# A change to a kernel

A Trainium2 kernel in Tile for eight cores. Each change is traced through the code before it is run; then its result is given, and at the end why.

## The inputs

From the reference program:

~~~python
D_MODEL = 1024
BATCH = 1
SEQ = 512
DEPTH = 1
N_META = 16
N_HEADS = 16
N_KV_HEADS = 4
HEAD_DIM = 64
Q_GROUP = N_HEADS // N_KV_HEADS
WINDOW = 128
BLOCK = 128
SSM_WIDTH = D_MODEL // 2
SSM_GROUP_CH = 16
SSM_GROUPS = SSM_WIDTH // SSM_GROUP_CH
SSM_STATE = 64
N_DIR = 2
DT_MIN = 1e-3
DT_MAX = 1e-1
D_FF = 2816
EPS = 1e-6
NEG = -1e30
ATTN_Q = N_HEADS * HEAD_DIM
ATTN_KV = N_KV_HEADS * HEAD_DIM
SPLITS = [ATTN_Q, ATTN_Q + ATTN_KV, ATTN_Q + 2 * ATTN_KV,
          ATTN_Q + 2 * ATTN_KV + SSM_WIDTH,
          ATTN_Q + 2 * ATTN_KV + SSM_WIDTH + D_MODEL]
IN_COLS = ATTN_Q + 2 * ATTN_KV + SSM_WIDTH + 2 * D_MODEL
kernel_name = "hybrid_s5_swa_macaron_encoder"
~~~

The reference program's inputs, by name, type and shape, before any split over the cores:

~~~text
x: bfloat16 [1, 512, 1024]
meta_tokens: bfloat16 [16, 1024]
ffn1_norm: bfloat16 [1, 1024]
ffn1_w_gate: bfloat16 [1, 1024, 2816]
ffn1_w_up: bfloat16 [1, 1024, 2816]
ffn1_w_down: bfloat16 [1, 2816, 1024]
mix_norm: bfloat16 [1, 1024]
w_in: bfloat16 [1, 1024, 4096]
ssm_lam_re: bfloat16 [1, 2, 32, 64]
ssm_lam_im: bfloat16 [1, 2, 32, 64]
ssm_log_dt: bfloat16 [1, 2, 32]
ssm_b_re: bfloat16 [1, 2, 32, 64, 16]
ssm_b_im: bfloat16 [1, 2, 32, 64, 16]
ssm_c_re: bfloat16 [1, 2, 32, 16, 64]
ssm_c_im: bfloat16 [1, 2, 32, 16, 64]
ssm_d: bfloat16 [1, 512]
ssm_w_glu: bfloat16 [1, 512, 512]
attn_sink: bfloat16 [1, 16]
w_branch_ssm: bfloat16 [1, 512, 1024]
w_branch_attn: bfloat16 [1, 1024, 1024]
w_out: bfloat16 [1, 1024, 1024]
ffn2_norm: bfloat16 [1, 1024]
ffn2_w_gate: bfloat16 [1, 1024, 2816]
ffn2_w_up: bfloat16 [1, 1024, 2816]
ffn2_w_down: bfloat16 [1, 2816, 1024]
final_norm: bfloat16 [1024]
~~~

## The kernel

This version passes the check below. Parts that the changes do not touch are left out, as marked.

~~~python
import numpy as np
from concourse import mybir
import concourse.bass as bass
AF = mybir.ActivationFunctionType
ALU = mybir.AluOpType
BF = mybir.dt.bfloat16
F32 = mybir.dt.float32
G = [list(range(8))]
ALLC = ("core_a", "core_b", "hbm")
FF = 352
FT = [(0, 128), (128, 128), (256, 96)]
EPS = 1e-6
def input_shard_spec():
    s = {}
    for n in ("ffn1", "ffn2"):
        s[n + "_w_gate"] = (None, None, ALLC)
        s[n + "_w_up"] = (None, None, ALLC)
        s[n + "_w_down"] = (None, ALLC, None)
    for n in ("ssm_lam_re", "ssm_lam_im", "ssm_log_dt", "ssm_b_re", "ssm_b_im", "ssm_c_re", "ssm_c_im"):
        s[n] = (None, None, ALLC)
    s["ssm_d"] = (None, ALLC)
    s["attn_sink"] = (None, ALLC)
    return s
# ... lines 24 to 43 left out
    def variant(rs):
        cols = []
        for r in rs:
            rel = r * 64 + np.arange(64) - 128
            d = np.abs(q - rel[None, :]).astype(np.float32)
            cols.append(np.where(d <= 128, d, np.float32(1e30)))
        return np.concatenate(cols + [np.zeros((128, 17), np.float32)], 1)
# ... lines 51 to 53 left out
def kernel(tc, ins, outs):
    nc = tc.nc
    out = outs[0]
    V, S, P, T, SP = nc.vector, nc.scalar, nc.gpsimd, nc.tensor, nc.sync
    ctab, ftab, dtab, stab = _tables()
    with tc.sbuf_pool(name="sb", bufs=1) as pool, tc.psum_pool(name="ps", bufs=1) as pp:
        region = tc.manual_schedule(engines={mybir.EngineType.PE, mybir.EngineType.Activation, mybir.EngineType.Pool, mybir.EngineType.DVE})
        region.__enter__()
        cur = [pool]
        work = [None]
        def phase(nm):
            if work[0] is not None:
                work[0].__exit__(None, None, None)
            work[0] = None
            if nm:
                work[0] = tc.sbuf_pool(name=nm, bufs=1, reuse_waits="tile")
                cur[0] = work[0].__enter__()
        phase("ph1")
        def sb(shape, dt, name, tag=None):
            return pool.tile(shape, dt, name=name, tag=tag or name)
        def sw(shape, dt, name, tag=None, bufs=1):
            return cur[0].tile(shape, dt, name=name, tag=tag or name, bufs=bufs)
        def psA(name, shape=(128, 512), dt=F32):
            return pp.tile(list(shape), dt, name=name, tag="A", bufs=4)
        def psB(name, shape=(128, 512), dt=F32):
            return pp.tile(list(shape), dt, name=name, tag="B", bufs=2)
        def psC(name, shape=(128, 512), dt=F32):
            return pp.tile(list(shape), dt, name=name, tag="C", bufs=2)
# ... lines 82 to 86 left out
        def load_x(hf):
            for rh in range(2):
                t = sw([128, 1024], BF, f"xt{hf}{rh}", tag="xt", bufs=4)
                xt[hf, rh] = t
                (S if (hf, rh) == (0, 1) else SP).dma_start(out=t[:], in_=xv[hf, 4 * rh:4 * rh + 4])
# ... lines 92 to 107 left out
        P.memset(onesm[:], 1.0 / 1024)
        def keep_warm(n):
            pw = psC("pw")
            for _ in range(n):
                T.matmul(pw[:], lhsT=ones[:], rhs=ones[:].unsqueeze(1).broadcast_to([128, 4, 128]), start=True, stop=True)
# ... lines 113 to 119 left out
        def load_small():
            for ri, ln in enumerate(("ssm_lam_re", "ssm_lam_im")):
                SP.dma_start(out=rawL[4 * ri:4 * ri + 4], in_=ins[ln][0].rearrange("d g p -> g d p"))
                yield
            for d in range(2):
                SP.dma_start(out=dtb[64 * d:64 * d + 64, :], in_=ins["ssm_log_dt"][0, d].partition_broadcast(64))
                yield
# ... lines 127 to 138 left out
        def load_cb(ri):
            cn, bn = (("ssm_c_re", "ssm_b_re"), ("ssm_c_im", "ssm_b_im"))[ri]
            P.dma_start(out=rawC[64 * ri:64 * ri + 64], in_=ins[cn][0].rearrange("d g c p -> (g c) d p"))
            for d in range(2):
                P.dma_start(out=Bt[64 * d:64 * d + 64, ri], in_=ins[bn][0, d].rearrange("g p c -> p g c"))
        load_cb(0)
        def cuts(n, k):
            e = [n * i // (2 * k) * 2 for i in range(k + 1)]
            return list(zip(e[:-1], e[1:]))
        w = {}
        def load_ffn(n, step):
            wg = sb([128, 8, FF], BF, n + "g", tag="wgate")
            wu = sb([128, 8, FF], BF, n + "u", tag="wup")
            wd = sb([128, 3, 1024], BF, n + "d", tag="wdown")
            w[n] = (wg, wu, wd)
            gsrc = ins[n + "_w_gate"][0].rearrange("(k p) n -> p k n", p=128)
            usrc = ins[n + "_w_up"][0].rearrange("(k p) n -> p k n", p=128)
            for k in range(0, 8, step):
                SP.dma_start(out=wg[:, k:k + step, :], in_=gsrc[:, k:k + step, :])
                next(small, None)
            for k in range(0, 8, step):
                SP.dma_start(out=wu[:, k:k + step, :], in_=usrc[:, k:k + step, :])
        def load_down(n):
            wd = w[n][2]
            for i, (o, m) in enumerate(FT):
                for c, e in cuts(1024, 1 if n == "ffn1" else 3):
                    SP.dma_start(out=wd[0:m, i, c:e], in_=ins[n + "_w_down"][0, o:o + m, c:e])
# ... lines 166 to 170 left out
        def pool_loads():
            load_cb(1)
            P.dma_start(out=dcol[:], in_=ins["ssm_d"][0].rearrange("(a q) -> q a", q=32))
            P.dma_start(out=g2[:], in_=ins["mix_norm"][0].rearrange("(k p) -> p k", p=128))
            P.dma_start(out=cf[:], in_=const_f[:, :])
            P.dma_start(out=sink[:], in_=ins["attn_sink"][0].partition_broadcast(128))
# ... lines 177 to 179 left out
        for hf in range(2):
# ... lines 181 to 204 left out
        def load_sq(nm, kk):
            t = (sw if nm == "w_out" else sb)([128, kk, 1024], BF, nm)
            s_ = ins[nm][0].rearrange("(k p) n -> p k n", p=128)
            for k in range(kk):
                for c, e in cuts(1024, 3):
                    SP.dma_start(out=t[:, k, c:e], in_=s_[:, k, c:e])
            return t
# ... lines 212 to 214 left out
        def copy(o, i):
            cnt[0] += 1
            if cnt[0] % 2:
                S.copy(o, i)
            else:
                V.tensor_copy(o, i)
        HX = sw([128, 2, 8, 8, 33], BF, "HX", tag="HX")
        def norm_sum(t, n, nm, use_act):
            xn = sw([128, 1024], BF, "xn" + nm, tag="xn", bufs=3)
            ss = sb([128, 1], F32, "ss" + nm)
            if use_act:
                S.activation(out=xn[0:n, :], in_=t[0:n, :], func=AF.Square, accum_out=ss[0:n, :])
            else:
                V.scalar_tensor_tensor(out=xn[0:n, :], in0=t[0:n, :], scalar=1.0, in1=t[0:n, :], op0=ALU.mult, op1=ALU.mult, accum_out=ss[0:n, :])
            return t, n, nm, xn, ss
        def norm_sum2(t, nm):
            xn = sw([128, 1024], BF, "xn" + nm, tag="xn", bufs=3)
            sa = sb([128, 1], F32, "sa" + nm)
            sc = sb([128, 1], F32, "sc" + nm)
            S.activation(out=xn[:, 0:512], in_=t[:, 0:512], func=AF.Square, accum_out=sa[:])
            V.scalar_tensor_tensor(out=xn[:, 512:1024], in0=t[:, 512:1024], scalar=1.0, in1=t[:, 512:1024], op0=ALU.mult, op1=ALU.mult, accum_out=sc[:])
            return t, nm, xn, sa, sc
        def norm_rs2(a):
            t, nm, xn, sa, sc = a
            ms = sb([128, 1], F32, "ms" + nm)
            V.tensor_scalar(out=ms[:], in0=sa[:], scalar1=1024 * EPS, scalar2=sc[:, 0:1], op0=ALU.add, op1=ALU.add)
            rs = sb([128, 1], F32, "rs" + nm)
            P.tensor_tensor(out=rs[:], in0=ms[:], in1=mhalf[:], op=ALU.pow)
            return t, 128, xn, rs
        def norm_rs(a):
            t, n, nm, xn, ss = a
            ms = sb([128, 1], F32, "ms" + nm)
            V.tensor_scalar(out=ms[0:n, :], in0=ss[0:n, :], scalar1=1.0 / 1024, scalar2=EPS, op0=ALU.mult, op1=ALU.add)
            rs = sb([128, 1], F32, "rs" + nm)
            P.tensor_tensor(out=rs[0:n, :], in0=ms[0:n, :], in1=mhalf[0:n, 0:1], op=ALU.pow)
            return t, n, xn, rs
        def norm_scale(a, k=1.0):
            t, n, xn, rs = a
            V.tensor_scalar(out=xn[0:n, :], in0=t[0:n, :], scalar1=rs[0:n, 0:1], scalar2=k, op0=ALU.mult, op1=ALU.mult)
            return xn
        xns = {}
        def x_tr(hf, rh):
            xn = xns[hf, rh]
            for kh in range(2):
                pt = psA(f"pt{hf}{rh}{kh}", (128, 4, 128), BF)
                for k in range(4):
                    T.transpose(out=pt[:, k, :], in_=xn[:, 512 * kh + 128 * k:512 * kh + 128 * k + 128], identity=ident)
                if kh == 0 or (hf, rh) == (1, 0):
                    for k in range(4):
                        kk = 4 * kh + k
                        S.activation(out=HX[:, hf, kk, 4 * rh:4 * rh + 4, 0:32], in_=pt[:, k, :].rearrange("p (r l) -> p r l", l=32), func=AF.Copy, scale=g1f[:, kk:kk + 1])
                else:
                    V.tensor_tensor(out=HX[:, hf, 4 * kh:4 * kh + 4, 4 * rh:4 * rh + 4, 0:32], in0=pt[:].rearrange("p k (r l) -> p k r l", l=32),
                                    in1=g1[:, 4 * kh:4 * kh + 4].unsqueeze(2).unsqueeze(3).broadcast_to([128, 4, 4, 32]), op=ALU.mult)
        def meta_tr():
            xn = xns["m"]
            pt = psC("ptm", (128, 8, 16), BF)
            for k in range(8):
                T.transpose(out=pt[:, k, :], in_=xn[0:16, 128 * k:128 * k + 128], identity=ident[0:16, 0:16])
            for hf in range(2):
                for k0 in (4, 0):
                    V.tensor_tensor(out=HX[:, hf, k0:k0 + 4, :, 32], in0=pt[:, k0:k0 + 4, 8 * hf:8 * hf + 8],
                                    in1=g1[:, k0:k0 + 4].unsqueeze(2).broadcast_to([128, 4, 8]), op=ALU.mult)
        def gate_up(n, hf, rhs, N, hook=lambda i, ph: None):
            wg, wu, _ = w[n]
            acts = []
            for i, (o, m) in enumerate(FT):
                pg = psA(f"pg{n}{hf}{i}")
                ks = (4, 5, 6, 7, 0, 1, 2, 3) if (i == 0 and n == "ffn1") else range(8)
                for k in ks:
                    T.matmul(pg[0:m, 0:N], lhsT=wg[:, k, o:o + m], rhs=rhs(k), start=(k == ks[0]), stop=(k == ks[7]))
                sg = pool.tile([128, 264], BF, name=f"sg{n}{hf}{i}", tag="sg", bufs=3)
                S.activation(out=sg[0:m, 0:N], in_=pg[0:m, 0:N], func=AF.Silu)
                hook(i, "g")
                pu = psA(f"pu{n}{hf}{i}")
                for k in range(8):
                    T.matmul(pu[0:m, 0:N], lhsT=wu[:, k, o:o + m], rhs=rhs(k), start=(k == 0), stop=(k == 7))
                a = pool.tile([128, 264], BF, name=f"act{n}{hf}{i}", tag="act", bufs=6)
# ... lines 293 to 313 left out
        HN = []
        def rms_T(hps, L, gcol, dst, nm):
            sq = pool.tile([128, 8, 64], BF, name="sq" + nm, tag="sq")
            S.activation(out=sq[:, :, 0:L], in_=hps, func=AF.Square)
            hg = pool.tile([128, 8, 64], F32, name="hg" + nm, tag="hg")
            V.tensor_tensor(out=hg[:, :, 0:L], in0=hps, in1=gcol[:].unsqueeze(2).broadcast_to([128, 8, L]), op=ALU.mult)
            yield
            pss = psC("pss" + nm)
            T.matmul(pss[0:L, 0:1], lhsT=onesf[0:1, 0:L], rhs=epst[:], start=True, stop=False)
            for c in range(8):
                T.matmul(pss[0:L, 0:1], lhsT=sq[:, c, 0:L], rhs=mean1[:], start=False, stop=(c == 7))
            rs = pool.tile([64, 1], F32, name="rsT" + nm, tag="rsT", bufs=2)
            ms = pool.tile([64, 1], F32, name="msT" + nm, tag="msT", bufs=2)
            V.tensor_copy(ms[0:L, :], pss[0:L, 0:1])
            P.tensor_tensor(out=rs[0:L, :], in0=ms[0:L, :], in1=mhalf[0:L, :], op=ALU.pow)
            dg = pool.tile([64, 64], F32, name="dgT" + nm, tag="dgT", bufs=2)
            P.tensor_scalar(out=dg[0:L, 0:L], in0=identf[0:L, 0:L], scalar1=rs[0:L, 0:1], scalar2=None, op0=ALU.mult)
            yield
            psr = psC("psr" + nm)
            T.matmul(psr[:, 0:L], lhsT=onesf[0:L, :], rhs=dg[0:L, 0:L], start=True, stop=True)
            V.tensor_tensor(out=dst, in0=hg[:, :, 0:L], in1=psr[:, 0:L].unsqueeze(1).broadcast_to([128, 8, L]), op=ALU.mult)
        def mid_half(hf, recv):
            ph = psC(f"ph{hf}")
            for c in range(8):
                T.matmul(ph[:, 33 * c:33 * c + 33], lhsT=xo[hf][0:33, 128 * c:128 * c + 128], rhs=ident[0:33, 0:33], start=(c == 0), stop=False)
            for r in range(8):
                T.matmul(ph[:, 0:264], lhsT=halfi, rhs=recv[:, r, :], start=False, stop=(r == 7))
            hv = ph[:, 0:264].rearrange("p (c l) -> p c l", l=33)
            if hf == 1:
                sq = sb([128, 512], BF, "sqm1", tag="sq")[:, 0:264]
                S.activation(out=sq, in_=ph[:, 0:264], func=AF.Square)
                hg = sb([128, 8, 64], F32, "hgm1", tag="hg")[:, :, 0:33]
                V.tensor_tensor(out=hg, in0=hv, in1=g2[:].unsqueeze(2).broadcast_to([128, 8, 33]), op=ALU.mult)
                pss = psC("pssm1")
                for c in range(8):
                    T.matmul(pss[:, 0:33], lhsT=onesm[:], rhs=sq[:, 33 * c:33 * c + 33], start=(c == 0), stop=(c == 7))
                rs = sb([128, 33], F32, "rsm1")
                S.activation(out=rs[:], in_=pss[:, 0:33], func=AF.Abs_reciprocal_sqrt, bias=epsv[:])
                V.tensor_tensor(out=hnO[:, hf, :, :], in0=hg, in1=rs[:].unsqueeze(1).broadcast_to([128, 8, 33]), op=ALU.mult)
                S.copy(h1T[:, :, hf, :], hv)
                with tc.collective(replica_groups=G, shared_outs=[HN[hf][:]], sems=1) as cc:
                    inc = cc.remote_dma_broadcast_einops(HN[hf][:].rearrange("p r c l -> p r (c l)"), hnO[:, hf, :, :].rearrange("p c l -> p (c l)"), remote_sem=cc.sems[0], repeat="R p f -> S p R f")
                    cc.wait_inc(cc.sems[0], inc, acquire=[HN[hf][:]])
                return
            rms = rms_T(hv, 33, g2, hnO[:, hf, :, :], f"m{hf}")
            next(rms)
            S.copy(h1T[:, :, hf, :], hv)
            yield
            next(rms)
            yield
            next(rms, None)
            with tc.collective(replica_groups=G, shared_outs=[HN[hf][:]], sems=1) as cc:
                inc = cc.remote_dma_broadcast_einops(HN[hf][:].rearrange("p r c l -> p r (c l)"), hnO[:, hf, :, :].rearrange("p c l -> p (c l)"), remote_sem=cc.sems[0], repeat="R p f -> S p R f")
                cc.wait_inc(cc.sems[0], inc, acquire=[HN[hf][:]])
        KT = sb([128, 8, 64], BF, "KT")
        VT = sb([128, 8, 64], BF, "VT")
        VMt = sb([128, 16], BF, "VMt")
        KM = sb([128, 17], BF, "KM")
        P.memset(KM[:, 16:17], 0.0)
        QT = sb([128, 8, 64], BF, "QT")
        Um = sb([128, 2, 2, 4, 33], BF, "Um")
        def proj_u(hf):
            pu = psA(f"pU{hf}")
            for gp in range(2):
                for k in range(8):
                    for s4 in range(4):
                        T.matmul(pu[32 * s4:32 * s4 + 32, 64 * gp:64 * gp + 64], lhsT=wuu[:, k, 32 * gp:32 * gp + 32],
                                 rhs=HN[hf][:, :, k, s4:32:4], start=(k == 0), stop=(k == 7), tile_position=(0, 32 * s4))
            for m in range(2):
                for gp in range(2):
                    o = Um[:, m, gp, :, 1:33].rearrange("p a (R h q) -> p R h q a", h=2, q=2)[:, :, hf]
                    i_ = pu[:, 64 * gp:64 * gp + 64].rearrange("p (R q a) -> p R q a", q=2, a=4)
                    if m == 0 or hf == 1:
                        V.tensor_scalar(out=o, in0=i_, scalar1=maskf[:, m:m + 1], scalar2=None, op0=ALU.mult)
                    else:
                        S.activation(out=o, in_=i_, func=AF.Copy, scale=maskf[:, m:m + 1])
        def proj_um(hf):
            pu = psC(f"pUm{hf}")
            for k in range(8):
                for gp in range(2):
                    for e in range(2):
                        s4 = 2 * e + hf
                        T.matmul(pu[32 * s4:32 * s4 + 32, 4 * gp:4 + 4 * gp], lhsT=wuu[:, k, 32 * gp:32 * gp + 32],
                                 rhs=HN[hf][:, e::2, k, 32], start=(k == 0 and gp == 0), stop=(k == 7 and gp == 1), tile_position=(0, 32 * s4))
            for m in range(2):
                for e in range(2):
                    s4 = 2 * e + hf
                    pr = slice(32 * s4, 32 * s4 + 32)
                    V.tensor_scalar(out=Um[pr, m, :, :, 0], in0=pu[pr, 0:8].rearrange("p (g a) -> p g a", g=2),
                                    scalar1=maskf[pr, m:m + 1], scalar2=None, op0=ALU.mult)
        def proj_kv(hf):
            pk = psA(f"pK{hf}")
            for k in range(8):
                T.matmul(pk[:, 0:264], lhsT=wk[:, k, :], rhs=HN[hf][:, :, k, :], start=(k == 0), stop=(k == 7))
            kx = pk[0:64, 0:264].rearrange("p (r l) -> p r l", l=33)
            vx = pk[64:128, 0:264].rearrange("p (r l) -> p r l", l=33)
            hs = slice(32 * hf, 32 * hf + 32)
            S.copy(KT[0:64, :, hs], kx[:, :, 0:32])
            S.copy(KM[0:64, 8 * hf:8 * hf + 8], kx[:, :, 32])
            S.copy(KT[64:128, :, hs], kx[:, :, 0:32])
            S.copy(KM[64:128, 8 * hf:8 * hf + 8], kx[:, :, 32])
            S.copy(VT[64:128, :, hs], vx[:, :, 0:32])
            S.copy(VMt[64:128, 8 * hf:8 * hf + 8], vx[:, :, 32])
        def proj_q(hf):
            pq = psA(f"pQ{hf}")
            for k in range(8):
                T.matmul(pq[:, 0:256], lhsT=wq[:, k, :], rhs=HN[hf][:, :, k, 0:32], start=(k == 0), stop=(k == 7))
            S.activation(out=QT[:, :, 32 * hf:32 * hf + 32], in_=pq[:, 0:256].rearrange("p (r l) -> p r l", l=32), func=AF.Copy, scale=-0.125)
        CL = sb([128, 2, 4, 288], BF, "CL")
        TT = sb([128, 2, 448], BF, "TT")
        BL = sb([128, 2, 2, 4, 128], BF, "BL")
# ... lines 425 to 427 left out
        W = sb([128, 264], F32, "W")
        CT = sw([128, 2, 4, 16], F32, "CT")
# ... lines 430 to 433 left out
        def ct_setup():
            ptc = psC("ptc", (128, 128), BF)
            T.transpose(out=ptc[:], in_=rawC[:].rearrange('p a b -> p (a b)'), identity=ident)
            V.tensor_copy(CT[:].rearrange("p a b c -> p (a b c)"), ptc[:])
        def pool_fills():
            P.memset(LPo[:], 0.0)
            P.memset(Bz[:], 0.0)
            P.memset(Dm[:], 0.0)
            P.memset(Pj[:], 0.0)
            P.memset(W[:], 0.0)
            P.tensor_copy(dcf[:], dcol[:])
            for gp in range(2):
                P.tensor_scalar(out=Dm[0:32, gp, 240:256], in0=cb[0:32, 260:276], scalar1=dcf[:, gp:gp + 1], scalar2=None, op0=ALU.mult)
        def ssm_setup():
            n4 = [0]
            def t4(k=1):
                n4[0] += 1
                return sw([128, 4] if k == 1 else [128, k, 4], F32, f"q4_{n4[0]}")
            def tt(a, b, op, k=1):
                o = t4(k)
                V.tensor_tensor(out=o[:], in0=a, in1=b, op=op)
                return o[:]
            def ts(a, s1, op0, s2=None, op1=None):
                o = t4()
                if op1 is None:
                    V.tensor_scalar(out=o[:], in0=a, scalar1=s1, scalar2=None, op0=op0)
                else:
                    V.tensor_scalar(out=o[:], in0=a, scalar1=s1, scalar2=s2, op0=op0, op1=op1)
                return o[:]
            def stt(a, sc, b, op0, op1):
                o = t4()
                V.scalar_tensor_tensor(out=o[:], in0=a, scalar=sc, in1=b, op0=op0, op1=op1)
                return o[:]
            def act(a, f, scale=1.0):
                o = t4()
                S.activation(out=o[:], in_=a, func=f, scale=scale)
                return o[:]
            def b2(v):
                return v.unsqueeze(1).broadcast_to([128, 2, 4])
            D = 0.17
# ... lines 474 to 510 left out
            LP = sw([128, 2, 17, 4], F32, "LP")
# ... lines 512 to 515 left out
            M = t4(2)
# ... lines 517 to 524 left out
            def double(tab, m, x1, x2):
                V.tensor_tensor(out=x1[:, :, 0:m, :], in0=tab[:, :, 1:1 + m, :], in1=tab[:, 0, m:m + 1, :].unsqueeze(1).broadcast_to([128, 2, m, 4]), op=ALU.mult)
                V.tensor_tensor(out=x2[:, :, 0:m, :], in0=tab[:, :, 1:1 + m, :], in1=tab[:, 1, m:m + 1, :].unsqueeze(1).broadcast_to([128, 2, m, 4]), op=ALU.mult)
                yield
                V.tensor_tensor(out=tab[:, 0, m + 1:2 * m + 1, :], in0=x1[:, 0, 0:m, :], in1=x2[:, 1, 0:m, :], op=ALU.subtract)
                V.tensor_tensor(out=tab[:, 1, m + 1:2 * m + 1, :], in0=x1[:, 1, 0:m, :], in1=x2[:, 0, 0:m, :], op=ALU.add)
                yield
            def doubles(tab, ms, x1, x2):
                for m in ms:
                    yield from double(tab, m, x1, x2)
# ... lines 535 to 538 left out
            FF_ = t4(2)
# ... lines 540 to 542 left out
            F = tt(FF_[:], b2(rden[:]), ALU.mult, 2)
# ... lines 544 to 556 left out
            BB = sw([128, 2, 4, 16], F32, "BB")
            u1 = sw([128, 2, 4, 16], F32, "u1")
            u2 = sw([128, 2, 4, 16], F32, "u2")
            def b16(v):
                return v.unsqueeze(1).unsqueeze(3).broadcast_to([128, 2, 4, 16])
# ... lines 562 to 565 left out
            for _ in lp:
                pass
            yield 0.9
            LBo = sw([128, 2, 16, 4], F32, "LBo")
# ... lines 570 to 581 left out
            LBB = sb([128, 2, 2, 4, 128], BF, "LBB")
            def lbb(E_, gp, ri, y1, y2):
                bb = lambda v: v[:, 2 * gp:2 * gp + 2, :].unsqueeze(1).broadcast_to([128, 16, 2, 16])
                lb = lambda v: v[:, :, 2 * gp:2 * gp + 2].unsqueeze(3).broadcast_to([128, 16, 2, 16])
                E_.tensor_tensor(out=y1, in0=bb(BB[:, ri]), in1=lb(LBo[:, 0]), op=ALU.mult)
                yield
                E_.tensor_tensor(out=y2, in0=bb(BB[:, 1 - ri]), in1=lb(LBo[:, 1]), op=ALU.mult)
                yield
                E_.tensor_tensor(out=LBB[:, ri, gp].rearrange("p a (s e c) -> p (a s) e c", e=2, c=16), in0=y1, in1=y2, op=ALU.subtract if ri == 0 else ALU.add)
                yield
            lbq.append(lbb(P, 1, 0, yy[:, 0], yy[:, 1]))
# ... lines 593 to 605 left out
            def bc(v):
                return v.unsqueeze(2).broadcast_to([128, 2, 18, 16])
            def bl(v):
                return v.rearrange("p k g -> p g k").unsqueeze(3).broadcast_to([128, 2, 18, 16])
            for ri in range(2):
                for h in range(2):
# ... lines 612 to 615 left out
                    V.tensor_tensor(out=v2[:], in0=bc(CT[:, 1 - ri, hs]), in1=bl(LPo[:, 1, :, hs]), op=ALU.mult)
                    next(ej, None)
                    yield 0.8
                    V.scalar_tensor_tensor(out=CL[:, ri, hs].rearrange("p g k -> p (g k)"), in0=v1[:].rearrange("p g k c -> p (g k c)"), scalar=1.0 if ri == 0 else -1.0,
                                           in1=v2[:].rearrange("p g k c -> p (g k c)"), op0=ALU.mult, op1=ALU.subtract)
                    next(ej, None)
                    yield 0.8
            for _ in ej:
                pass
            V.tensor_copy(Pj[0:64, :, 1:33, :], Ej[0:64, :, 0:32, :])
            V.tensor_copy(Pj[64:128, :, 0:32, :], Ej[64:128, :, 1:33, :])
            yield 0.4
            for ri in range(2):
                for _ in lbb(V, 0, ri, v1[:, 0:2, 0:16, :].rearrange("p e s c -> p s e c"), v2[:, 0:2, 0:16, :].rearrange("p e s c -> p s e c")):
                    yield 0.6
            setup_done[0] = True
            yield 0.0
            for gp in range(2):
                pT = psB(f"pT{gp}")
                for s4 in range(4):
                    o = (3 - s4) * 16
                    po_ = pT[32 * s4:32 * s4 + 32, :]
                    T.matmul(po_[:, 0:448], lhsT=ident[:, 0:32], rhs=Dm[:, gp, o:o + 448], start=True, stop=False, tile_position=(0, 32 * s4))
                    for idx in range(4):
                        e, ri = idx // 2, idx % 2
                        g = 2 * gp + e
                        T.matmul(po_[:, 0:256 - o], lhsT=Bz[:, 1, ri, g, :], rhs=CL[:, ri, g, 32 + o:288], start=False, stop=False, tile_position=(0, 32 * s4))
                        T.matmul(po_[:, 240 - o:448], lhsT=Bz[:, 0, ri, g, :], rhs=CL[:, ri, g, 0:208 + o], start=False, stop=(idx == 3), tile_position=(0, 32 * s4))
                S.copy(TT[:, gp, :], pT[:, 0:448])
                yield 0.0
            for ri in range(2):
                pl = psC(f"pl{ri}", (128, 8, 128), BF)
                for i in range(8):
                    T.transpose(out=pl[:, i, :], in_=LBB[:, ri, i // 4, i % 4, :], identity=ident)
                V.tensor_copy(BL[:, ri].rearrange("p a b c -> p (a b) c"), pl[:])
        lbq = []
        setup_done = [False]
        VAR = [(0, 401, 6), (401, 273, 4), (674, 273, 4)]
        def bias_make():
            sf = sb([128, 2], F32, "sf")
            P.tensor_scalar(out=sf[:], in0=sink[:], scalar1=-1.0, scalar2=None, op0=ALU.mult)
            for h in range(2):
                S.activation(out=bias[:, h, :], in_=dist[:], func=AF.Copy, scale=slope[:, h:h + 1])
            for h in range(2):
                for o, n, _ in VAR:
                    P.tensor_copy(bias[:, h, o + n - 1:o + n], sf[:, h:h + 1])
        def v_setup():
            pv = psA("pv", (128, 5, 64), BF)
            for b in range(4):
                T.transpose(out=pv[:, b, :], in_=VT[64:128, 2 * b:2 * b + 2, :].rearrange("p r l -> p (r l)"), identity=ident[64:128, 64:128])
            T.transpose(out=pv[0:16, 4, :], in_=VMt[64:128, :], identity=ident[64:128, 64:128])
            V.tensor_copy(Vk[:], pv[:, 0:4, :])
            V.tensor_copy(Vm[0:16, :], pv[0:16, 4, :])
        at = {}
        def blk(i):
            b, h = i // 2, i % 2
            o, n, nr = VAR[1 if b == 0 else 2 if b == 3 else 0]
            return b, h, o, n, nr, (0 if b == 0 else 2 * b - 2)
        def att_s(i):
            b, h, o, n, nr, r0 = blk(i)
            pr = slice(64 * h, 64 * h + 64)
            ps = psA(f"sc{i}")
            q = QT[pr, 2 * b:2 * b + 2, :].rearrange("p r l -> p (r l)")
            T.matmul(ps[:, 0:64 * nr], lhsT=q, rhs=KT[pr, r0:r0 + nr, :].rearrange("p r l -> p (r l)"), start=True, stop=True)
            T.matmul(ps[:, 64 * nr:n], lhsT=q, rhs=KM[pr, :], start=True, stop=True)
            at["s", i] = ps
        def att_m(i):
            b, h, o, n, nr, r0 = blk(i)
            s = cur[0].tile([128, 401], F32, name=f"s{i}", tag="s", bufs=3)
            mn = cur[0].tile([128, 1], F32, name=f"mn{i}", tag="mn", bufs=3)
            V.tensor_tensor_reduce(out=s[:, 0:n], in0=at["s", i][:, 0:n], in1=bias[:, h, o:o + n], scale=1.0, scalar=3.0e38, op0=ALU.add, op1=ALU.min, accum_out=mn[:])
            at["sb", i] = s, mn
        def att_e(i):
            b, h, o, n, nr, r0 = blk(i)
            s, mn = at["sb", i]
            p = cur[0].tile([128, 401], BF, name=f"p{i}", tag="p", bufs=3)
            if h == 0:
                at["sm", b] = cur[0].tile([128, 2], F32, name=f"sm{b}", tag="sm", bufs=3)
            S.activation(out=p[:, 0:n], in_=s[:, 0:n], func=AF.Exp, scale=-1.0, bias=mn[:], accum_out=at["sm", b][:, h:h + 1])
            at["p", i] = p
        def att_t(i):
            b, h, o, n, nr, r0 = blk(i)
            nb = nr // 2
            p = at["p", i]
            pt = psB(f"ptp{i}", (128, 4, 128), BF)
            for j in range(nb):
                T.transpose(out=pt[:, j, :], in_=p[:, 128 * j:128 * j + 128], identity=ident)
            T.transpose(out=pt[0:17, 3, :], in_=p[:, 64 * nr:n], identity=ident)
            pT = cur[0].tile([128, 4, 128], BF, name=f"pT{i}", tag="pTs", bufs=5)
            cp = V.tensor_copy if i % 2 == 0 else S.copy
            cp(pT[:, 0:nb, :], pt[:, 0:nb, :])
            cp(pT[0:17, 3, :], pt[0:17, 3, :])
            at["t", i] = pT
        def att_v(b):
            _, _, o, n, nr, r0 = blk(2 * b)
            nb = nr // 2
            Pt = [at["t", 2 * b], at["t", 2 * b + 1]]
            py = psC(f"py{b}")
            b0 = r0 // 2
            for j in range(nb + 1):
                for h in range(2):
                    T.matmul(py[64 * h:64 * h + 64, 0:128], lhsT=Vk[:, b0 + j, :] if j < nb else Vm[:, :], rhs=Pt[h][:, j, :] if j < nb else Pt[h][0:17, 3, :],
                             start=(j == 0), stop=False, tile_position=(0, 64 * h))
            rc2 = at["rc", b]
            for h in range(2):
                T.matmul(py[64 * h:64 * h + 64, 128:256], lhsT=rc2[:, h:h + 1].broadcast_to([128, 64]), rhs=identf[:], start=False, stop=True, tile_position=(0, 64 * h))
            rc = cur[0].tile([128, 128], F32, name=f"rc{b}", tag="rc", bufs=2)
            S.copy(rc[:], py[:, 128:256])
            at["y", b] = py, rc
        def att_r(b):
            rc2 = cur[0].tile([128, 2], F32, name=f"rq{b}", tag="rq", bufs=2)
            V.reciprocal(out=rc2[:], in_=at["sm", b][:])
            at["rc", b] = rc2
        def att_w(b):
            py, rc = at["y", b]
            V.tensor_tensor(out=yT[:, 128 * b:128 * b + 128], in0=py[:, 0:128], in1=rc[:], op=ALU.mult)
        def ssm_main(res):
            pb = psC("pb")
            bv = pb[:, 0:264].rearrange("p (r g j) -> p r g j", r=2, g=4)
            for ri in range(2):
                for gp in range(2):
                    for a in range(4):
                        T.matmul(bv[:, ri, 2 * gp:2 * gp + 2, :], lhsT=BL[:, ri, gp, a, :], rhs=Um[:, :, gp, a, :], start=(a == 0), stop=(a == 3))
            yield
            def tab(t, i):
                return t[:, i].rearrange("p j g -> p g j")
            t1 = sw([128, 2, 4, 33], F32, "st1")
            t2 = sw([128, 2, 4, 33], F32, "st2")
            w_ = sw([128, 2, 4, 33], F32, "sw")
            for ri in range(2):
                V.tensor_tensor(out=t1[:, ri], in0=bv[:, ri], in1=tab(Ej, 0), op=ALU.mult)
                V.tensor_tensor(out=t2[:, ri], in0=bv[:, ri], in1=tab(Ej, 1), op=ALU.mult)
            V.tensor_tensor(out=w_[:, 0], in0=t1[:, 0], in1=t2[:, 1], op=ALU.add)
            V.tensor_tensor(out=w_[:, 1], in0=t1[:, 1], in1=t2[:, 0], op=ALU.subtract)
            yield
            wf = w_[:].rearrange("p r g j -> p (r g j)")
            rf = R16[:].rearrange("p r g j -> p (r g j)")
            V.tensor_tensor_scan(out=W[0:64, 1:264], data0=rf[0:64, 0:263], data1=wf[0:64, 0:263], initial=0.0, op0=ALU.mult, op1=ALU.add)
            V.tensor_tensor_scan(out=W[64:128, 262::-1], data0=rf[64:128, 263:0:-1], data1=wf[64:128, 263:0:-1], initial=0.0, op0=ALU.mult, op1=ALU.add)
            Wv = W[:].rearrange("p (r g j) -> p r g j", r=2, g=4)
            for ri in range(2):
                V.tensor_tensor(out=t1[:, ri], in0=Wv[:, ri], in1=tab(Pj, 0), op=ALU.mult)
                V.tensor_tensor(out=t2[:, ri], in0=Wv[:, ri], in1=tab(Pj, 1), op=ALU.mult)
            V.tensor_tensor(out=X[:, 0], in0=t1[:, 0], in1=t2[:, 1], op=ALU.subtract)
            V.tensor_tensor(out=X[:, 1], in0=t1[:, 1], in1=t2[:, 0], op=ALU.add)
            yield
            py = psC("pyS")
            for e in range(2):
                for a in range(4):
                    for gp in range(2):
                        T.matmul(py[32 * gp:32 * gp + 32, 256 * e:256 * e + 256], lhsT=Um[:, e, gp, a, 1:33], rhs=TT[:, gp, (12 - 4 * a) * 16:(12 - 4 * a) * 16 + 256], start=(a == 0 and e == 0), stop=False, tile_position=(0, 32 * gp))
            for e in range(2):
                for ri in range(2):
                    for gp in range(2):
                        T.matmul(py[32 * gp:32 * gp + 32, 256 * e:256 * e + 256], lhsT=X[:, ri, 2 * gp + e, 1:33], rhs=CL[:, ri, 2 * gp + e, 16:272], start=False, stop=(ri == 1 and e == 1), tile_position=(0, 32 * gp))
            yield
            y2 = sw([64, 512], F32, "y2")
            S.activation(out=y2[:], in_=py[0:64, :], func=AF.Square)
            yield
            V.scalar_tensor_tensor(out=y2[:], in0=y2[:], scalar=1.0 / 0.044715, in1=py[0:64, :], op0=ALU.add, op1=ALU.mult)
            yield
            S.activation(out=y2[:], in_=y2[:], func=AF.Tanh, scale=0.044715 * 0.7978845608028654)
            yield
            for e in range(2):
                V.scalar_tensor_tensor(out=z[:, :, e, :], in0=y2[:, 256 * e:256 * e + 256].rearrange("p (t c) -> p t c", c=16), scalar=1.0,
                                       in1=py[0:64, 256 * e:256 * e + 256].rearrange("p (t c) -> p t c", c=16), op0=ALU.add, op1=ALU.mult)
            zz = sw([64, 512], BF, "zz")
            zv = zz[:].rearrange("p (r g f) -> p r g f", r=8, g=2)
            with tc.collective(replica_groups=G, shared_outs=[zz[:]], sems=1) as cc:
                inc = 0
                for gp in range(2):
                    inc += cc.remote_dma_broadcast_einops(zv[:, :, gp, :], z[32 * gp:32 * gp + 32].rearrange("p t e c -> p t (e c)"), remote_sem=cc.sems[0], rearrange="R (S q) t f -> S (q t) R f")
                cc.wait_inc(cc.sems[0], inc, acquire=[zz[:]])
            res.append(zz)
        tgs = sb([128, 8, 64], BF, "tgs")
        tga = sb([128, 8, 64], BF, "tga")
        def gates(dst, off, nm, hc):
            pg = psB(f"pgt{nm}{hc}")
            for c in range(4):
                for k in range(8):
                    o = off + 512 * hc + 128 * c
                    T.matmul(pg[:, 64 * c:64 * c + 64], lhsT=wgt[:, k, o:o + 128], rhs=hnO[:, :, k, 0:32], start=(k == 0), stop=(k == 7))
            gq.append(lambda: S.activation(out=dst[:, 4 * hc:4 * hc + 4, :].rearrange("p c l -> p (c l)"), in_=pg[:, 0:256], func=AF.Tanh, scale=0.5))
        gq = []
        setup = ssm_setup()
        credit = [0.0]
        def pump(budget):
            credit[0] += budget
            while credit[0] > 0 and not setup_done[0]:
                credit[0] -= next(setup)
        def pool_step(k):
            while k and lbq:
                if next(lbq[0], 1) == 1:
                    lbq.pop(0)
                else:
                    k -= 1
        onesf = sb([64, 128], F32, "onesf")
        identf = sb([128, 128], F32, "identf")
        keep_warm(11)
        n0 = norm_rs2(norm_sum2(xt[0, 0], "00"))
        n1 = norm_rs2(norm_sum2(xt[0, 1], "01"))
        P.tensor_copy(g1f[:], g1[:])
        xns[0, 0] = norm_scale(n0, 32.0)
        nm_ = norm_sum(xm, 16, "m", True)
        xns[0, 1] = norm_scale(n1, 32.0)
        nm_ = norm_rs(nm_)
        x_tr(0, 0)
        x_tr(0, 1)
        xns["m"] = norm_scale(nm_)
        keep_warm(3)
        meta_tr()
        next(setup)
        next(setup)
        next(setup)
        pool_loads()
        P.memset(onesf[:], 1.0)
# ... lines 832 to 834 left out
        def hook0(i, ph):
            if (i, ph) == (0, "g"):
                pump(0.8)
                tmp[0] = norm_rs(norm_sum(xt[1, 0], 128, "10", True))
            if (i, ph) == (0, "u"):
                tmp[1] = norm_sum(xt[1, 1], 128, "11", True)
                pump(1.0)
            if (i, ph) == (1, "g"):
                xns[1, 0] = norm_scale(tmp[0])
                tmp[1] = norm_rs(tmp[1])
                pool_fills()
                ct_setup()
                pump(0.4)
            if (i, ph) == (1, "u"):
                xns[1, 1] = norm_scale(tmp[1])
                pump(0.4)
            if (i, ph) == (2, "g"):
                x_tr(1, 0)
            if (i, ph) == (2, "u"):
                x_tr(1, 1)
                pump(0.3)
            if ph == "d":
                pump(0.4)
        r0 = ffn1_half(0, hook0)
        HN += [sb([128, 8, 8, 33], BF, f"HN{hf}") for hf in range(2)]
        m0 = mid_half(0, r0)
        def hook1(i, ph):
            if ph == "u":
                pump((0.6, 0.6, 0.0)[i])
            if ph == "g":
                pump((0.9, 0.9, 0.5)[i])
            if (i, ph) == (0, "u"):
                pool_step(3)
            if (i, ph) == (1, "u"):
                next(m0)
                pump(0.9)
            if (i, ph) == (2, "g"):
                next(m0)
            if (i, ph) == (2, "d"):
                next(m0, None)
            if ph == "d" and i > 2:
                pump(0.35)
        r1 = ffn1_half(1, hook1)
        S.activation(out=warm[:], in_=ones[:, 0:1], func=AF.Abs_reciprocal_sqrt)
        pool_step(9)
        pump(4.0)
        proj_u(0)
        proj_q(0)
        proj_kv(0)
        proj_um(0)
        pump(99.0)
        next(setup)
        for _ in mid_half(1, r1):
            pass
        for _ in setup:
            pass
        phase("ph2")
        bias = sw([128, 2, 947], F32, "bias")
        Vk = sw([128, 4, 64], BF, "Vk")
        Vm = sw([17, 64], BF, "Vm")
        P.memset(Vm[:], 0.0)
        yT = sw([128, 512], BF, "yT")
        X = sw([128, 2, 4, 33], BF, "X")
        z = sw([64, 16, 2, 16], BF, "z")
        bias_make()
        g3 = sb([128, 8], BF, "g3")
        P.dma_start(out=g3[:], in_=ins["ffn2_norm"][0].rearrange("(k p) -> p k", p=128))
        gf = sb([128, 256], BF, "gf")
        for qd in range(4):
# ... lines 904 to 908 left out
        def glu():
            pz = psC("pz", (128, 4, 64), BF)
            for k in range(4):
                T.transpose(out=pz[:, k, :], in_=zz[:, 128 * k:128 * k + 128], identity=ident[0:64, 0:64])
            zT = sw([128, 4, 64], BF, "zT")
            V.tensor_copy(zT[:], pz[:])
            yield
            pgl = psC("pgl")
            for c in range(4):
                for k in range(4):
                    T.matmul(pgl[:, 64 * c:64 * c + 64], lhsT=wglu[:, k, 128 * c:128 * c + 128], rhs=zT[:, k, :], start=(k == 0), stop=(k == 3))
            tgl = sw([128, 256], BF, "tgl")
            S.activation(out=tgl[:], in_=pgl[:, 0:256], func=AF.Tanh, scale=0.25)
            ys = sw([128, 4, 64], BF, "ys")
            V.scalar_tensor_tensor(out=ys[:].rearrange("p c l -> p (c l)"), in0=tgl[:], scalar=1.0, in1=zT[:].rearrange("p c l -> p (c l)"), op0=ALU.add, op1=ALU.mult)
            yield
            p1 = psB("p1")
            for c in range(8):
                for k in range(4):
                    T.matmul(p1[:, 64 * c:64 * c + 64], lhsT=wbs[:, k, 128 * c:128 * c + 128], rhs=ys[:, k, :], start=(k == 0), stop=(k == 3))
            mA = sw([128, 512], F32, "mA")
            V.scalar_tensor_tensor(out=mA[:], in0=tgs[:].rearrange("p c l -> p (c l)"), scalar=1.0, in1=p1[:], op0=ALU.add, op1=ALU.mult)
            glu_res.append(mA)
        zres = []
        sm_ = ssm_main(zres)
        S.activation(out=warm[:], in_=ones[:, 0:1], func=AF.Exp)
        proj_u(1)
        proj_q(1)
        proj_kv(1)
        proj_um(1)
        next(sm_)
        att_s(0)
        att_s(1)
        next(sm_)
        v_setup()
        att_s(2)
        att_s(3)
        gates(tgs, 0, "s", 0)
        gates(tgs, 0, "s", 1)
        att_m(0)
        att_m(1)
        att_e(0)
        gq.pop(0)()
        att_e(1)
        gq.pop(0)()
        gates(tga, 1024, "a", 0)
        next(sm_)
        next(sm_)
        next(sm_)
        att_m(2)
        gq.pop(0)()
        att_e(2)
        next(sm_)
        next(sm_)
        att_m(3)
        att_t(0)
        att_t(1)
        next(sm_, None)
        att_e(3)
        zz = zres[0]
        gl = glu()
        att_s(4)
        att_s(5)
        gates(tga, 1024, "a", 1)
        att_m(4)
        att_r(0)
        att_e(4)
        att_m(5)
        gq.pop(0)()
        att_e(5)
        att_t(2)
        att_t(3)
        att_v(0)
        att_w(0)
        att_s(6)
        att_s(7)
        att_m(6)
        att_r(1)
        att_e(6)
        att_m(7)
        att_e(7)
        att_t(4)
        att_t(5)
        att_v(1)
        att_w(1)
        att_r(2)
        att_r(3)
        att_t(6)
        att_t(7)
        next(gl)
        att_v(2)
        att_w(2)
        att_v(3)
        att_w(3)
        next(gl)
        S.activation(out=warm[:], in_=ones[:, 0:1], func=AF.Abs_reciprocal_sqrt)
        yr = sw([128, 8, 64], BF, "yr")
        with tc.collective(replica_groups=G, shared_outs=[yr[:]], sems=1) as cc:
            inc = cc.remote_dma_broadcast_einops(yr[:], yT[:].rearrange("p (s l) -> p s l", l=64), remote_sem=cc.sems[0], rearrange="R p S f -> S p R f")
            cc.wait_inc(cc.sems[0], inc, acquire=[yr[:]])
        next(gl, None)
        keep_warm(1)
        mA = glu_res[0]
        mB = sw([128, 512], F32, "mB")
        mg = sw([128, 8, 64], BF, "mg")
        for hc in range(2):
            p2 = psB(f"p2{hc}")
            cs_ = slice(256 * hc, 256 * hc + 256)
            for c in range(4):
                for k in range(8):
                    T.matmul(p2[:, 64 * c:64 * c + 64], lhsT=wba[:, k, 512 * hc + 128 * c:512 * hc + 128 * c + 128], rhs=yr[:, k, :], start=(k == 0), stop=(k == 7))
            V.scalar_tensor_tensor(out=mB[:, cs_], in0=tga[:].rearrange("p c l -> p (c l)")[:, cs_], scalar=1.0, in1=p2[:, 0:256], op0=ALU.add, op1=ALU.mult)
            V.scalar_tensor_tensor(out=mg[:].rearrange("p c l -> p (c l)")[:, cs_], in0=mA[:, cs_], scalar=0.25, in1=mB[:, cs_], op0=ALU.mult, op1=ALU.add)
        h2T = sb([128, 8, 64], F32, "h2T")
# ... lines 1023 to 1025 left out
        for hc in range(2):
            po = psC(f"po{hc}")
            for c in range(4):
                for k in range(8):
# ... lines 1030 to 1034 left out
            V.tensor_tensor(out=hg2[:, c4, :], in0=h2T[:, c4, :], in1=g3[:, c4].unsqueeze(2).broadcast_to([128, 4, 64]), op=ALU.mult)
        pss = psA("pss2")
        for c in range(8):
            T.matmul(pss[:, 0:64], lhsT=onesm[:], rhs=sq2[:, c, :], start=(c == 0), stop=(c == 7))
        rs2 = sb([128, 64], F32, "rs2")
        S.activation(out=rs2[:], in_=pss[:, 0:64], func=AF.Abs_reciprocal_sqrt, bias=epsv[:])
        S.activation(out=warm[:], in_=ones[:, 0:1], func=AF.Silu)
        keep_warm(6)
        hn2 = sb([128, 2, 8, 32], BF, "hn2")
        HN2 = []
        for hf in range(2):
# ... lines 1046 to 1055 left out
        def ffn2_gate_up(hf, hook=lambda i, ph: None):
            rhs = lambda k: HN2[hf].rearrange("p r (k t i) -> p k t r i", k=8, t=2)[:, k]
            return gate_up("ffn2", hf, rhs, 256, hook)
        def ffn2_down(hf, acts, ts_, mid=lambda: None):
            nt = len(ts_)
            nm = f"{hf}{ts_[0]}"
            wd = w["ffn2"][2]
            pdn = sw([128, 2, 1024], BF, f"pdn{nm}", tag="pdn", bufs=3)[:, 0:nt, :]
            for j, t in enumerate(ts_):
                for c in range(2):
                    pd = psB(f"pe{nm}{t}{c}")
                    for i, (o, m) in enumerate(FT):
                        T.matmul(pd[:], lhsT=acts[i][0:m, 128 * t:128 * t + 128], rhs=wd[0:m, i, 512 * c:512 * c + 512], start=(i == 0), stop=(i == 2))
                    (V.tensor_copy if c else S.copy)(pdn[:, j, 512 * c:512 * c + 512], pd[:])
            mid()
            rd = sw([128, 2, 1024], BF, f"rd{nm}", tag=f"rd{nm}")[:, 0:nt, :]
# ... lines 1072 to 1076 left out
        def final_half(hf, rds):
            nm = f"{hf}"
            ph = psC(f"phf{nm}")
            for c in range(2):
                for part_ in (h2h, h2l):
                    for qd in range(4):
                        T.matmul(ph[32 * qd:32 * qd + 32, 128 * c:128 * c + 128], lhsT=part_[:, 2 * qd + c, 32 * hf:32 * hf + 32], rhs=ident,
                                 start=(c == 0 and part_ is h2h), stop=False, tile_position=(0, 32 * qd))
            yield
            for t, rd in rds:
                for qd in range(4):
                    T.matmul(ph[32 * qd:32 * qd + 32, 0:256], lhsT=sel[:, t, :], rhs=rd[:, 256 * qd:256 * qd + 256], start=False, stop=(t == 1), tile_position=(0, 32 * qd))
            sqf = pool.tile([128, 256], BF, name=f"sqf{nm}", tag="sqf")
# ... lines 1090 to 1113 left out
        def hookB(i, ph):
            if (i, ph) == (0, "u"):
                next(f0)
            if (i, ph) == (1, "u"):
                next(f0)
            if (i, ph) == (2, "g"):
                next(f0)
# ... lines 1121 to 1124 left out
        for _ in final_half(1, rds):
# ... lines 1126 to 1129 left out
~~~

## The check

Each version is built for the chip and then run in the instruction-level simulator with its race detector on. The run must end, and the outputs must be finite and agree with the reference within bounds. A version can fail by a data race, a semaphore race, a deadlock, NaN or inf, wrong values, a read of memory that it has not written, or a refusal by the build. The simulator fills memory that was never written with NaN and refuses most reads of bytes that still belong to an earlier tile. Tile gives a tile its slot at its first write; tiles of one tag take their slots in the order in which the code first writes them, while other ready work may be reordered; a deadlock over slots is found when the kernel is built.

## Change 1, to the kernel above

~~~diff
--- before.py
+++ after.py
@@ -259,7 +259,7 @@
                 pt = psA(f"pt{hf}{rh}{kh}", (128, 4, 128), BF)
                 for k in range(4):
                     T.transpose(out=pt[:, k, :], in_=xn[:, 512 * kh + 128 * k:512 * kh + 128 * k + 128], identity=ident)
-                if kh == 0 or (hf, rh) == (1, 0):
+                if (kh == 0 if hf == 0 else rh == 0):
                     for k in range(4):
                         kk = 4 * kh + k
                         S.activation(out=HX[:, hf, kk, 4 * rh:4 * rh + 4, 0:32], in_=pt[:, k, :].rearrange("p (r l) -> p r l", l=32), func=AF.Copy, scale=g1f[:, kk:kk + 1])
@@ -628,6 +628,7 @@
             for ri in range(2):
                 for _ in lbb(V, 0, ri, v1[:, 0:2, 0:16, :].rearrange("p e s c -> p s e c"), v2[:, 0:2, 0:16, :].rearrange("p e s c -> p s e c")):
                     yield 0.6
+                lbb_half[0] = True
             setup_done[0] = True
             yield 0.0
             for gp in range(2):
@@ -650,6 +651,7 @@
                 V.tensor_copy(BL[:, ri].rearrange("p a b c -> p (a b) c"), pl[:])
         lbq = []
         setup_done = [False]
+        lbb_half = [False]
         VAR = [(0, 401, 6), (401, 273, 4), (674, 273, 4)]
         def bias_make():
             sf = sb([128, 2], F32, "sf")
@@ -660,7 +662,7 @@
                 for o, n, _ in VAR:
                     P.tensor_copy(bias[:, h, o + n - 1:o + n], sf[:, h:h + 1])
         def v_setup():
-            pv = psA("pv", (128, 5, 64), BF)
+            pv = psC("pv", (128, 5, 64), BF)
             for b in range(4):
                 T.transpose(out=pv[:, b, :], in_=VT[64:128, 2 * b:2 * b + 2, :].rearrange("p r l -> p (r l)"), identity=ident[64:128, 64:128])
             T.transpose(out=pv[0:16, 4, :], in_=VMt[64:128, :], identity=ident[64:128, 64:128])
@@ -688,7 +690,7 @@
         def att_e(i):
             b, h, o, n, nr, r0 = blk(i)
             s, mn = at["sb", i]
-            p = cur[0].tile([128, 401], BF, name=f"p{i}", tag="p", bufs=3)
+            p = cur[0].tile([128, 401], BF, name=f"p{i}", tag="p", bufs=5)
             if h == 0:
                 at["sm", b] = cur[0].tile([128, 2], F32, name=f"sm{b}", tag="sm", bufs=3)
             S.activation(out=p[:, 0:n], in_=s[:, 0:n], func=AF.Exp, scale=-1.0, bias=mn[:], accum_out=at["sm", b][:, h:h + 1])
@@ -862,7 +864,7 @@
             if ph == "u":
                 pump((0.6, 0.6, 0.0)[i])
             if ph == "g":
-                pump((0.9, 0.9, 0.5)[i])
+                pump((0.9, 0.9, 0.0)[i])
             if (i, ph) == (0, "u"):
                 pool_step(3)
             if (i, ph) == (1, "u"):
@@ -879,13 +881,15 @@
         pool_step(9)
         pump(4.0)
         proj_u(0)
+        proj_um(0)
         proj_q(0)
         proj_kv(0)
-        proj_um(0)
+        while not lbb_half[0]:
+            next(setup)
+        for _ in mid_half(1, r1):
+            pass
         pump(99.0)
         next(setup)
-        for _ in mid_half(1, r1):
-            pass
         for _ in setup:
             pass
         phase("ph2")
@@ -933,73 +937,74 @@
         sm_ = ssm_main(zres)
         S.activation(out=warm[:], in_=ones[:, 0:1], func=AF.Exp)
         proj_u(1)
+        proj_um(1)
         proj_q(1)
         proj_kv(1)
-        proj_um(1)
         next(sm_)
         att_s(0)
         att_s(1)
         next(sm_)
-        v_setup()
         att_s(2)
         att_s(3)
+        v_setup()
+        att_m(0)
+        att_e(0)
+        att_m(1)
+        att_e(1)
+        keep_warm(2)
         gates(tgs, 0, "s", 0)
+        next(sm_)
+        att_t(1)
+        att_t(0)
+        gq.pop(0)()
+        att_m(2)
+        att_e(2)
         gates(tgs, 0, "s", 1)
-        att_m(0)
-        att_m(1)
-        att_e(0)
+        next(sm_)
         gq.pop(0)()
-        att_e(1)
-        gq.pop(0)()
-        gates(tga, 1024, "a", 0)
+        att_m(3)
+        att_e(3)
+        att_s(4)
+        att_s(5)
+        next(sm_)
+        att_m(4)
+        att_e(4)
+        att_t(2)
+        att_t(3)
         next(sm_)
         next(sm_)
-        next(sm_)
-        att_m(2)
-        gq.pop(0)()
-        att_e(2)
-        next(sm_)
-        next(sm_)
-        att_m(3)
-        att_t(0)
-        att_t(1)
+        att_r(0)
+        att_v(0)
+        att_m(5)
+        att_e(5)
         next(sm_, None)
-        att_e(3)
         zz = zres[0]
         gl = glu()
-        att_s(4)
-        att_s(5)
-        gates(tga, 1024, "a", 1)
-        att_m(4)
-        att_r(0)
-        att_e(4)
-        att_m(5)
-        gq.pop(0)()
-        att_e(5)
-        att_t(2)
-        att_t(3)
-        att_v(0)
+        gates(tga, 1024, "a", 0)
         att_w(0)
         att_s(6)
         att_s(7)
         att_m(6)
+        att_e(6)
+        att_t(4)
+        att_t(5)
         att_r(1)
-        att_e(6)
         att_m(7)
         att_e(7)
-        att_t(4)
-        att_t(5)
         att_v(1)
         att_w(1)
+        gq.pop(0)()
+        gates(tga, 1024, "a", 1)
+        att_t(6)
+        att_t(7)
         att_r(2)
         att_r(3)
-        att_t(6)
-        att_t(7)
-        next(gl)
         att_v(2)
         att_w(2)
         att_v(3)
         att_w(3)
+        gq.pop(0)()
+        next(gl)
         next(gl)
         S.activation(out=warm[:], in_=ones[:, 0:1], func=AF.Abs_reciprocal_sqrt)
         yr = sw([128, 8, 64], BF, "yr")
~~~

### Trace

1. The hunks in the diff's order.
- `x_tr`: the condition choosing S or V for the PSUM-to-`HX` evacuation.
- `ssm_setup`: sets `lbb_half[0]` inside the `ri` loop.
- `lbb_half = [False]`: a Python list.
- `v_setup`: `pv` moves from PSUM tag A (4 slots) to C (2).
- `att_e`: tag `p` goes from 3 to 5 buffers.
- `hook1`: the budget at (2,"g") goes from 0.5 to 0.0.
- After `pump(4.0)`: `proj_um(0)` moves ahead of `proj_q(0)`; `mid_half(1, r1)` moves ahead of the end of setup.
- Phase 2: `proj_um(1)` moves up; `sm_`, `att_*`, `gates`, `gq.pop` and `gl` calls are reordered, with one added `keep_warm(2)` (tag C).

2. `x_tr` by cases. For `hf` 0, S takes `kh` 0 and V takes `kh` 1, as before. For (1,0) both are S, as before. For (1,1) both are V; previously `kh` 0 was S. The V branch slices `4 * kh:4 * kh + 4`, valid for `kh` = 0, and multiplies by `g1`, the vector copied into `g1f`. All of `HX` is still written, so nothing is lost.

3. Is `lbb_half` bound before use, and does its loop end? The list exists before `setup = ssm_setup()`. `while not lbb_half[0]: next(setup)` runs until the `ri` = 0 `lbb` is exhausted; that same `next` sets the flag, issues the first `ri` = 1 op and yields. If `pump(4.0)` already got that far, the loop takes zero trips. `pump(99.0)` then reaches `setup_done`, `next(setup)` emits the first `pT`, and `for _ in setup` drains the rest. No StopIteration arises.

4. Could the missing 0.5 leave `LBB` partly unwritten? `lbq` must be filled before `pool_step(9)`. `pool_step(3)` already expects work at (0,"u"), before the changed (2,"g") trip. Each `lbb` has three ops, so nine steps are ample for two of them. The later appends and their yields are in left-out lines; this cannot be counted, and stays a small open risk.

5. Does `mid_half(1)` being earlier create a cycle? The C order is `pUm0`, `ph1`, `pssm1`, `pl0`, `pl1`. The `pUm0` readers are V ops issued before. `ph1` waits for `r1`, whose sends precede this point. With `hf == 1` the generator yields nothing and runs to its `return`. The remaining `lbb` ops on V do not feed it. It closes on `ffn1_half(1, hook1)` coming earlier. Moving `proj_um(0)` only changes the order of writes to `Um` column 0, disjoint from columns 1:33.

6. Phase 2, tag A: `pU1`, `pQ1`, `pK1`, `sc0`, then `sc1`, `sc2`, `sc3` reuse the first three, read by V or S earlier. `sc4` and `sc5` need `att_m(0)` and `att_m(1)`; `sc6` and `sc7` need `att_m(2)` and `att_m(3)`. All of these are earlier in the code.

7. Tag C: `pUm1`, `pb`, `pv`, `pw`, `pyS`, `py0`, `py1`, and so on. `pv` needs `pUm1` drained (V, earlier). `pw` needs `pb` drained by the second `next(sm_)`, earlier. `pyS` takes the slot of `pv`, after the `Vk`/`Vm` copies, or that of `pw`, which has no reader; both come earlier. `py0` takes the other one, while `pyS` stays open until the `z` writes. `att_w(0)` ends `py0` before `att_v(1)`. `pz` and `pgl` follow `att_w(3)`. At most two are live.

8. Tag B, two slots, early part: `pgts0`, `ptp1`, `ptp0`. `ptp0` comes before the `gq.pop(0)()` that reads `pgts0`. S has only the two `pT1` copies before that Tanh, and they need `ptp1`, issued earlier on PE. So even waiting on `pgts0` ends. `pgts1` is popped before `ptp2`.

9. Tag B, later part: `pgta0` is held across `att_t(4)` and `att_t(5)`; its pop follows `att_w(1)`. The S copies of `ptp5` precede the pop. If `ptp5` were bound to the slot of `pgta0`, PE would wait for the Tanh, and the Tanh would sit behind a copy waiting for PE: a cycle. Must it take that slot? Slots are taken from a free pool at first write, not by a fixed rotation. `ptp4` is released by `V.tensor_copy` (4 is even), independent of S from the `ptp5` copies on, so `ptp5` takes that one. The same holds for `pgta1`, `ptp6` and `ptp7`: `ptp6` is emptied by V. The suspicion closes on `cp = V.tensor_copy if i % 2 == 0 else S.copy`, given the free pool.

10. `sm_` calls: two before `att_s(2)`, one after `gates(tgs, 0, "s", 0)`, one after the second gates, one after `att_s(5)`, two after `att_t(3)`, then `next(sm_, None)`. That is eight for seven yields, so `zres[0]` exists. `gq` pops come out as s0, s1, a0, a1, each after its append. `next(gl)` twice, then the later `next(gl, None)`: `glu` has two yields, so `glu_res` is filled.

11. Data names. `at["rc", b]` is set by `att_r(b)` before each `att_v(b)`. `att_v(1)` uses `at["t", 2]` and `at["t", 3]`, made earlier; likewise for 2 and 3. `sm3` first appears in `att_e(6)`, after `att_r(0)` frees `sm0`. The sixth `pTs` tile, `pT5`, needs one freed by `att_v(0)`, issued before; `pT7` needs one freed by `att_v(1)`, also before. `rq` for `att_r(3)` follows `att_v(1)`. `s` and `mn` at depth 3 never need an unissued `att_e`.

12. Cross-engine circularity around `att_v(0)`: V runs `att_m(4)`, the `ptp2` copy, the `y2` op, `att_r(0)`, `att_m(5)`, `z`, `att_w(0)`. S runs Square, `att_e(4)`, the `ptp3` copies, Tanh, the `rc` copy, `att_e(5)`. Tanh waits for the V `y2` op, which waits for Square, issued earlier. The `rc` copy waits for PE, which waits for `att_r(0)`. It is acyclic.

13. Hardware rules. `pv` is bf16, 640 bytes, inside one 2 KiB bank; the Trainium skill says engines must be kept apart by bank and quadrant, and Tile's ordering of same-bank accesses covers the one reader and one writer here. The two extra `p` buffers add about 1.6 KiB per partition; the total cannot be formed from the printed lines.

14. Weighing: no certain fault emerges. The riskiest new access is the `ptp5` transpose while `pgta0` is open, closed by the V copy of `ptp4` and allocation from a free pool. Lesser risks are the unseen `lbq` timing and SBUF space. The forecast is a pass, with deadlock as the main alternative.

Verdict before the run: it passes the check (chance of passing: 77 in 100).

### Result

The version passed the check.

## Why change 1 passed

A near version deadlocked:

~~~text
concourse.bass_interp.DeadlockException: Deadlock detected!
Tile pv_1425 (needed by I-1426, InstMatmult from kernel.py::667) is waiting for a slot of tag 'A' of pool 'ps' (bufs=4); all of that tag's slots are held by sc0_1404, sc1_1407, sc2_1419, sc3_1422.
If the tiles on a line above must be live at the same time, raise bufs= for their tag or give some of them another tag.
Core 0, ins I-1427, InstMatmult from kernel.py::667 deadlocked waiting for instruction I-1426, InstMatmult from kernel.py::667 to start in instruction I-1427
Core 0, ins I-1428, InstMatmult from kernel.py::667 deadlocked waiting for instruction I-1427, InstMatmult from kernel.py::667 to start in instruction I-1428
[cut]
~~~

From that version to this one:

~~~diff
--- before.py
+++ after.py
@@ -663,5 +663,5 @@
                     P.tensor_copy(bias[:, h, o + n - 1:o + n], sf[:, h:h + 1])
         def v_setup():
-            pv = psA("pv", (128, 5, 64), BF)
+            pv = psC("pv", (128, 5, 64), BF)
             for b in range(4):
                 T.transpose(out=pv[:, b, :], in_=VT[64:128, 2 * b:2 * b + 2, :].rearrange("p r l -> p (r l)"), identity=ident[64:128, 64:128])
~~~

The most fragile place is `v_setup()`, which change 1 moves behind `att_s(2)` and `att_s(3)`. Tag A has four slots (`bufs=4`). At that point `sc0` to `sc3` hold all of them, and each is released only by its `att_m`, where `V.tensor_tensor_reduce` reads it. `att_m(0)` stands after `v_setup()` in the code, and `V.tensor_copy(Vk[:], pv[:, 0:4, :])` stands before it on the same engine, one that `tc.manual_schedule` lists.

With `pv` in tag A the transposes would wait for a score slot, the `Vk` copy for the transposes, and the release of `sc0` behind that copy. The near version, which differs only in `psA`/`psC` for `pv`, reports the first link: `pv_1425` "is waiting for a slot of tag 'A'", all held by `sc0_1404`, `sc1_1407`, `sc2_1419`, `sc3_1422`. The V link comes from the code; the shown part of the message does not name it, so it is likely rather than stated.

`pv = psC("pv", (128, 5, 64), BF)` keeps it right: tag C has two slots, and `pUm1` and `pb` have their V readers before `v_setup()`.

In the starting kernel `v_setup()` came before `att_s(2)`, so only `sc0` and `sc1` were open and tag A sufficed. The deciding rule, slots freed only after a tile's readers, comes from code and message.

On a chip. No chip run of this version is shown, and a pass in the simulator leaves that open.

The trace in hindsight. Step 7 decided it: "`pv` needs `pUm1` drained (V, earlier)". Steps 6 and 7 together give the safe state, yet no step asks what `pv` in tag A would do: step 6 leaves `pv` out and, past `sc3`, asks only about later scores ("`sc4` and `sc5` need `att_m(0)` and `att_m(1)`", then `sc6` and `sc7`), so the danger closed by the new tag was never named. Step 14 ranked `ptp5` first instead; the pass settles that doubt.

The recounts agree: eight `sm_` calls for seven yields, 640 bytes for `pv`, `pT5` the sixth `pTs` tile. Step 4 rested on left-out `lbq` lines and step 13 on a space total that cannot be formed; the pass settles both for the simulator.

To carry over. When a PSUM user is moved behind more producers of its tag, count the tiles of that tag open there and check whether their releasing reads stand behind the moved block's own copy on the same engine. Also check that the tag it is moved to has a slot whose readers come earlier.
